# A change to a kernel

A Trainium2 kernel in Tile. Each change is traced through the code before it is run; then its result is given, and at the end why.

## The inputs

From the reference program:

~~~python
D_MODEL = 1024
BATCH = 1
SEQ = 512
DEPTH = 1
N_META = 16
POOL_WIDTH = D_MODEL // 2
POOL_WINDOWS = (2, 4, 8, 16)
POOL_GROUP = POOL_WIDTH // len(POOL_WINDOWS)
N_HEADS = 8
HEAD_DIM = 64
ATTN_WIDTH = N_HEADS * HEAD_DIM
Q_BLOCK = 128
RMS_EPS = 1e-6
IN_SIZES = (POOL_WIDTH, POOL_WIDTH, ATTN_WIDTH, ATTN_WIDTH, ATTN_WIDTH, ATTN_WIDTH, N_HEADS, D_MODEL, D_MODEL)
N_IN = 2 * POOL_WIDTH + 4 * ATTN_WIDTH + N_HEADS + 2 * D_MODEL
N_HEADS_2 = D_MODEL // HEAD_DIM
N_SB_HEADS = N_HEADS_2 // 2
N_CA_HEADS = N_HEADS_2 - N_SB_HEADS
D_SB = N_SB_HEADS * HEAD_DIM
D_CA = N_CA_HEADS * HEAD_DIM
D_IN = 3 * D_SB + 3 * D_CA
D_FF = 4 * D_MODEL
CHUNK = 64
LEFT_CHUNKS = 8
BAND = (LEFT_CHUNKS + 1) * CHUNK
REL_CLIP = 128
N_REL = 2 * REL_CLIP + 1
EPS = 1e-6
NEG_INF = -1e30
_drawn_inputs = setup_inputs
def setup_inputs(seed=0):
    out = dict(first_inputs(seed))
    for name, value in second_inputs(seed + 1).items():
        if name != "x":
            out[name + "_2"] = value
    return out
def setup_inputs(seed=0):
    import zlib
    import numpy as np
    out = dict(_drawn_inputs(seed))
    spreads = {}
    factors = {'meta_tokens': 3.465,
     'norm_g': 6.23,
     'final_norm_g': 2.872,
     'g_norm1_2': 8.0,
     'g_q_2': 8.0,
     'g_k_2': 8.0,
     'rel_bias_2': 8.0,
     'g_norm2_2': 8.0,
     'b_ada_2': 3.408}
    for name, (base, spread) in spreads.items():
        noise = np.random.default_rng([zlib.crc32(name.encode()), seed]).standard_normal(out[name].shape)
        drawn = base * np.exp(spread * noise) if base else spread * noise
        out[name] = __import__('jax').numpy.asarray(drawn.astype(out[name].dtype))
    for name, factor in factors.items():
        out[name] = (out[name] * factor).astype(out[name].dtype)
    return out
~~~

## The kernel

This version passes the check below. Parts that the changes do not touch are left out, as marked.

~~~python
from contextlib import ExitStack
import concourse.bass as bass
import concourse.tile as tile
from concourse import mybir
from concourse._compat import with_exitstack
from concourse.masks import make_identity
F32 = mybir.dt.float32
F32R = mybir.dt.float32r
AF = mybir.ActivationFunctionType
OP = mybir.AluOpType
AX = mybir.AxisListType
PSUM = bass.MemoryType.PSUM
D = 1024
S = 512
NM = 16
NP = S + NM
KT = D // 128
FF = 4 * D
NEG = -1e30
# ... lines 20 to 28 stand in the diff
def hybrid_then_adaln_block(ctx, tc, a, out, tap=None):
    nc = tc.nc
    pe, act, dve, pool, sp = nc.tensor, nc.scalar, nc.vector, nc.gpsimd, nc.sync
    consts = ctx.enter_context(tc.tile_pool(name="consts", bufs=1))
    wts = ctx.enter_context(tc.tile_pool(name="wts", bufs=1))
    resid = ctx.enter_context(tc.tile_pool(name="resid", bufs=1))
    hpool = ctx.enter_context(tc.tile_pool(name="hpool", bufs=1))
    small = ctx.enter_context(tc.tile_pool(name="small", bufs=1))
    pbank = ctx.enter_context(tc.tile_pool(name="pbank", bufs=1, space=PSUM))
# ... lines 38 to 68 stand in the diff
        step = width if step is None else step
        return bass.AP(tensor=x.tensor, offset=x.offset + r0 * width + c0, ap=[[step, n], [1, ncols]])
    def wcols(x, width, c0, ncols, kt=KT, r0=0):
        return bass.AP(tensor=x.tensor, offset=x.offset + r0 * width + c0,
                       ap=[[width, 128], [128 * width, kt], [1, ncols]])
    def bcast(x, off, n, parts=128):
        return bass.AP(tensor=x.tensor, offset=x.offset + off, ap=[[0, parts], [1, n]])
    lo_turn = [0]
    def lo_of(dst, raw, hi, eng=None):
        (eng or pool).tensor_tensor(dst, raw, f(hi), op=OP.subtract)
    def split(dst_hi, dst_lo, raw, eng=None):
        act.copy(dst_hi, raw)
        lo_of(dst_lo, raw, dst_hi, eng)
    def weights(aps, shape, hi=None, lo=None):
        raw = wts.tile([128] + shape, F32, name="wr", tag="wr", bufs=4)
        if len(aps) == 1:
            sp.dma_start(raw, aps[0])
        else:
            n = shape[0] // len(aps)
            for i, x in enumerate(aps):
                sp.dma_start(raw[:, i * n:(i + 1) * n, :], x)
        if hi is None:
            hi = wts.tile([128] + shape, F32R, name="wh", tag="wh", bufs=3)
            lo = wts.tile([128] + shape, F32R, name="wl", tag="wl", bufs=3)
        lo_turn[0] += 1
        split(hi, lo, raw, dve if lo_turn[0] % 4 == 0 else pool)
        return hi, lo
    def mm3(ps, lh, ll, rh, rl, start, stop):
# ... lines 97 to 115 stand in the diff
    pool.memset(ones_f, 1.0)
    nones = consts.tile([128, 128], F32R, name="nones")
    dve.tensor_scalar(nones, ones_f, -1.0, None, op0=OP.mult)
    sel = consts.tile([104, 8], F32R, name="sel")
    dve.memset(f(sel), 0.0)
    for q in (0, 32, 64, 96):
        dve.tensor_scalar(sel[q:q + 8, :], ident[q:q + 8, q:q + 8], -1.0, None, op0=OP.mult)
    NV = 78
    V_G1, V_G2, V_PS, V_BA, V_C, V_GQ, V_GK = 0, 8, 16, 20, 68, 76, 77
    vc = consts.tile([128, NV], F32, name="vc")
    mod = consts.tile([128, 48], F32, name="mod")
    scl = consts.tile([128, 4, 8], F32, name="scl")
# ... lines 128 to 135 left out
        ps = bank()
# ... lines 137 to 140 left out
        act.activation(e, c, AF.Exp, scale=-1.0)
# ... lines 142 to 146 left out
    def ada(v, k):
        raw = wts.tile([128, D], F32, name="wr", tag="wr", bufs=4)
        sp.dma_start(raw, rows(a["w_ada_2"], 128 * k, 128, 6 * D, v * D, D))
        cs = vc[:, V_C + k:V_C + k + 1]
# ... lines 151 to 165 left out
        ps = bank()
# ... lines 167 to 174 left out
    xr = [resid.tile([128, D], F32, name="xr", tag="xr", bufs=4) for _ in range(4)]
    def sigmoid(dst, ps):
        act.activation(dst, ps, AF.Abs)
        act.activation(dst, dst, AF.Exp, scale=-1.0)
        act.activation(dst, dst, AF.Ln, bias=1.0)
        dve.scalar_tensor_tensor(dst, ps, 0.0, dst, op0=OP.min, op1=OP.subtract)
        act.activation(dst, dst, AF.Exp)
    todo = []
    def ada_step(n=1):
        for _ in range(n):
            if todo:
                ada(*todo.pop(0))
    work = ctx.enter_context(tc.tile_pool(name="work", bufs=1))
    dram = ctx.enter_context(tc.tile_pool(name="dram", bufs=1, space=bass.MemoryType.DRAM))
    BUFS = {"QK": 2, "PT": 3, "Y": 4, "V": 1, "T": 6, "Z": 2, "PTm": 2, "strip": 1, "Cm": 1, "yt": 1, "Vm": 1}
    def wt(shape, tag, dt=F32):
        return work.tile(shape, dt, name=tag, tag=tag, bufs=BUFS[tag])
    def gated(shape, tag, late, dt=F32):
        t = wt(shape, tag, dt)
        dve.tensor_copy(t[:, :1], late[:shape[0], :1])
        return t
    tri_f = wt([128, 128], "T")
    pool.affine_select(tri_f, ones_f, pattern=[[-1, 128]], base=0, channel_multiplier=1,
# ... lines 198 to 206 stand in the diff
    x_meta = wt([128, D], "PT")[:NM]
    sp.dma_start(x_meta, a["meta_tokens"])
    gnb = wt([128, D], "QK")
    sp.dma_start(xr[0], rows(a["x"], 0, 128, D, 0, D))
    sp.dma_start(gnb, bcast(a["norm_g"], 0, D))
    wv = {}
    wvt = {}
    def load_wv(i):
        n = 256 + 8 * i
        hi = wt([128, KT, n], "Y", F32R)
        lo = wt([128, KT, n], "Y", F32R)
# ... lines 218 to 226 left out
    for t in range(1, 4):
        sp.dma_start(xr[t], rows(a["x"], 128 * t, 128, D, 0, D))
        if t == 1:
            load_wv(1)
    bfb = sm([128, 8], "bfb", 1)
    sp.dma_start(bfb, bcast(a["b_forget"], 0, 8))
    hh = [hpool.tile([128, 4, NP], F32R, name="hh", tag="h", bufs=4) for _ in range(2)]
    hl = [hpool.tile([128, 4, NP], F32R, name="hl", tag="h", bufs=4) for _ in range(2)]
    def h_of(k, c0, n):
        return hh[k // 4][:, k % 4, c0:c0 + n], hl[k // 4][:, k % 4, c0:c0 + n]
    def first_norm(x, np_, c0):
# ... lines 238 to 244 stand in the diff
            for k in range(4):
                pe.transpose(ps[:, k, :np_], xn[:, 512 * b + 128 * k:512 * b + 128 * k + 128], ident[:np_, :np_])
            act.copy(hh[b][:, :, c0:c0 + np_], ps[:, :, :np_])
            dve.tensor_tensor(hl[b][:, :, c0:c0 + np_], ps[:, :, :np_], f(hh[b][:, :, c0:c0 + np_]),
                              op=OP.subtract)
    V = wt([128, 4, 512], "V")
    Vm = wt([NM, 512], "Vm")
    fl = sm([128, 5, 8], "fl", 1)
    dve.memset(fl, 0.0)
    def v_tile(t):
        c0, np_ = (0, NM) if t == 4 else (NM + 128 * t, 128)
        dst = Vm if t == 4 else V[:, t, :]
        for i in range(2):
            ps = bank()
            wh, wl = wv[i]
# ... lines 260 to 278 left out
    pool.affine_select(UT, UT, pattern=[[1, NP]], base=0, channel_multiplier=-1, compare_op=OP.is_ge, fill=0.0)
# ... lines 280 to 285 left out
    act.activation(ab, ab, AF.Exp, scale=-1.0)
    act.activation(ab, ab, AF.Ln, bias=1.0)
# ... lines 288 to 299 left out
    for src, c0, n in ((cm, 0, NM), (cr, NM, S)):
# ... lines 301 to 304 left out
    def mtile(c0, cols, src, width, out_cb):
        wh, wl = weights([wcols(src, width, c0, 128)], [KT, 128])
# ... lines 307 to 319 left out
    QK, SZ = {}, {}
    def w_in_tile(c0, cols, cb):
        return mtile(c0, cols, a["w_in"], IN_N, cb)
    def qk1(p):
        qk = wt([128, 2080], "QK", F32R)
        qh, ql, kh, kl = QK[p] = qk[:, 0:512], qk[:, 512:1024], qk[:, 1024:1552], qk[:, 1552:2080]
        def q_out(_, ps):
            act.activation(qh, ps, AF.Copy, scale=0.125)
            dve.scalar_tensor_tensor(ql, ps, 0.125, f(qh), op0=OP.mult, op1=OP.subtract)
        def k_out(i, ps):
            s = slice(264 * i, 264 * i + 264)
            act.copy(kh[:, s], ps[:, :264])
# ... lines 332 to 386 stand in the diff
            tm = ptj[:NM, i + 1, :] if i < 3 else bank()[:NM, :128]
            for j in range(i + 1):
                pe.transpose(ptj[:, j, :], x[:, NM + 128 * j:NM + 128 * j + 128], ident)
            pe.transpose(tm, x[:, :NM], ident)
            if i % 2:
                act.copy(PT[:, :i + 1, s], ptj[:, :i + 1, :])
                dve.tensor_copy(PTm[:, s], tm)
            else:
                dve.tensor_copy(PT[:, :i + 1, s], ptj[:, :i + 1, :])
                act.copy(PTm[:, s], tm)
            return 110 * (i + 2)
        def values(p):
# ... lines 399 to 405 stand in the diff
                    pe.matmul(po[64 * e:64 * e + 64, c0:], lhs, rhs, start=j < 0, stop=j == 3)
                yield 450 if j < 0 else 450 - 112 * j
            yt = wt([128, 512], "yt")
# ... lines 409 to 429 stand in the diff
        u = U[g] = wt([128, NP], "T")
        def out_cb(i, ps):
            act.copy(u[:, 264 * i:264 * i + 264], ps[:, :264])
        yield from w_in_tile(C_U + 128 * g, ALL, out_cb)
        prev, w = u, 1
        for q in range(g + 1):
            s = wt([128, NP], "T")
            pool.tensor_tensor(s[:, 2 * w - 1:], prev[:, 2 * w - 1:], prev[:, w - 1:NP - w], op=OP.add)
            prev, w = s, 2 * w
        pf = prev[:, NM:]
        dve.scalar_tensor_tensor(pf, pf, 1.0 / w, u[:, NM:], op0=OP.mult, op1=OP.subtract)
        pp = resid.tile([128, 2, 512], F32R, name="xp", tag="xr", bufs=4)
        U[g] = (pp[:, 0, :], pp[:, 1, :])
        split(*U[g], pf, dve)
    def zp(g):
        sz = resid.tile([128, 512], F32, name="xz", tag="xr", bufs=4)
        def out_cb(_, ps):
            sigmoid(sz, ps)
            dve.tensor_tensor(sz, sz, ps, op=OP.mult)
        yield from w_in_tile(C_ZP + 128 * g, REAL, out_cb)
        ps = bank()
        mm3(ps, PW[0][:, g, :], PW[1][:, g, :], *U[g], True, True)
        yield 650
        dve.scalar_tensor_tensor(sz, ps, vc[:, V_PS + g:V_PS + g + 1], sz, op0=OP.mult, op1=OP.mult)
# ... lines 454 to 464 stand in the diff
        for b, (c, yh, yl) in enumerate(((C_GP, yph, ypl), (C_GA, yah, yal))):
            sg = sgs[:, b, :]
# ... lines 467 to 485 stand in the diff
        pw = resid.tile([128, 2, 4, 128], F32R, name="pw", tag="xr", bufs=4)
# ... lines 487 to 502 stand in the diff
            t32 = tmp([128, 2, 256])
            for q in range(2):
                k = 2 * b + q
                for i, tt in enumerate(tts):
                    pe.transpose(ps[:, q, 128 * i:128 * i + 128], t[i][k // 4][:, 128 * (k % 4):128 * (k % 4) + 128], ident)
                if q:
                    act.activation(t32[:, q, :], ps[:, q, :], AF.Identity, scale=gcol[:, k:k + 1], bias=bcol[:, k:k + 1])
                else:
                    dve.tensor_scalar(t32[:, q, :], ps[:, q, :], gcol[:, k:k + 1], bcol[:, k:k + 1], op0=OP.mult, op1=OP.add)
# ... lines 512 to 526 stand in the diff
    gfb = wt([128, D], "V")
    sp.dma_start(gfb, bcast(a["final_norm_g"], 0, D))
# ... lines 529 to 559 stand in the diff
    for t in range(4):
        x = resid.tile([128, D], F32, name="xr", tag="xr", bufs=4)
        dve.tensor_copy(x[:, :1], f(mh[1][:, 1 + t // 2, :1]))
# ... lines 563 to 572 stand in the diff
    def load_gt(v, late):
        gtp[v] = [gated([128, 512], "PTm", late) for _ in range(2)]
        for n in range(2):
            sp.dma_start(gtp[v][n], bcast(a["b_ada_2"], v * D + 512 * n, 512))
    w_in2 = a["w_in_2"]
    late = f(mh[1][:, 1, :1])
    idbd = gated([128, 256], "Cm", late, F32R)
    identr, bd = idbd[:, :128], idbd[:, 128:]
    dve.memset(f(bd), 0.0)
    dve.tensor_copy(identr, ident)
    for q in range(2):
        dve.tensor_copy(bd[64 * q:64 * q + 64, 64 * q:64 * q + 64], ones_f[64 * q:64 * q + 64, :64])
# ... lines 585 to 591 left out
    MX = [None, None]
    def v2_weights(c):
        vh, vl = wt([128, KT, 256], "Y", F32R), wt([128, KT, 256], "Y", F32R)
        base = (1024, 1280, 2560, 2816)[c]
# ... lines 596 to 599 left out
    def v2_tile(c, t, w):
        ps = bank()
        for k in range(KT):
            h, l = h_of(k, 128 * t, 128)
            mm3(ps[:, :256], h, l, w[0][:, k, :], w[1][:, k, :], k == 0, k == KT - 1)
            yield 325
        act.copy(V2[t][:, 256 * c:256 * c + 256], ps[:, :256])
    def v2_chunk(c):
        pss = [bank() for _ in range(4)]
        base = (1024, 1280, 2560, 2816)[c]
        for kk in range(2):
            wh, wl = weights([wcols(w_in2, 3 * D, base, 256, 4, 512 * kk)], [4, 256])
            for t in range(4):
                for q in range(4):
                    k = 4 * kk + q
                    h, l = h_of(k, 128 * t, 128)
                    mm3(pss[t][:, :256], h, l, wh[:, q, :], wl[:, q, :], k == 0, k == KT - 1)
                    yield 325
# ... lines 618 to 630 stand in the diff
    def w_in2_tile(c0, cb):
        return mtile(c0, [(0, 512)], w_in2, 3 * D, cb)
    def qk2_sb(p):
        qk = wt([128, 2048], "QK", F32R)
        qh, ql, kh, kl = QK2[p] = [qk[:, 512 * i:512 * i + 512] for i in range(4)]
        def q_out(_, ps):
            act.activation(qh, ps, AF.Copy, scale=0.125)
            dve.scalar_tensor_tensor(ql, ps, 0.125, f(qh), op0=OP.mult, op1=OP.subtract)
# ... lines 639 to 678 stand in the diff
            n = 512 - 128 * j
            for e in range(2):
                hc = slice(128 * p + 64 * e, 128 * p + 64 * e + 64)
                pe.matmul(po[64 * e:64 * e + 64, 128 * j:], V2[j][:, hc], W[e][:, WOFF[j]:WOFF[j] + n],
# ... lines 683 to 689 stand in the diff
        def first(p, j, e):
            qh, ql, kh, kl = QK2[p]
            r = slice(64 * e, 64 * e + 64)
            if j == 3:
                st[p, e] = (wt([128, 1408], "Y", F32R), wt([128, 1408], "Y", F32R), wt([128, 1280], "PT"))
                for x in st[p, e][:2]:
                    pool.memset(f(x[:, 1152:1280]), 0.0)
            sh, sl, _ = st[p, e]
            c0 = 128 * j
            n = 512 - c0
            cN = min(c0, 256)
# ... lines 701 to 713 left out
        def second(p, j, e):
            sh, sl, WT = st[p, e]
            ps = Z.pop((p, j, e))
            c0, n = 128 * j, 512 - 128 * j
            t = 0
            for part in (sh, sl):
                for j2 in range(3, j - 1, -1):
                    d0 = min(128 * j2, 256)
                    t += (512 - d0) / 2.4
                    pe.matmul(ps[:, d0:], ntri if j2 == j else nones, part[:, SOFF[j2]:SOFF[j2] + 512 - d0],
                              start=False, stop=part is sl and j2 == j, skip_group_check=True)
# ... lines 725 to 741 stand in the diff
        st, P = {}, {}
        def scores(p, i, e):
            qh, ql, kh, kl = QK2[4 + p]
            r = slice(64 * e, 64 * e + 64)
            h = 2 * p + e
            if i == 0:
                bs = gated([128, 512], "Z", QK2[4 + p][3].bitcast(F32))
                sp.dma_start(bs, rows(a["band"], 128 * h, 128, 512, 0, 512))
                pool.memset(bs[:64, 448:], NEG)
                st[p, e] = (bs, wt([128, 1280], "PT"))
            bs = st[p, e][0]
            L = 128 * (i + 1)
            N = max(L, 256)
# ... lines 755 to 757 left out
            nmx, sums = sm([128, 1], "nmx"), sm([128, 1], "sums")
# ... lines 759 to 764 left out
        def turn(p, i, e):
            x = P.pop((p, i, e))
            PT = st[p, e][1]
            pt = bank().rearrange("p (j n) -> p j n", j=4)
            for j in range(i + 1):
                pe.transpose(pt[:, j, :], x[:, 128 * j:128 * j + 128], ident)
            for j in range(i + 1):
                o = WOFF[j] + 128 * (i - j)
                if (i + j) % 2:
                    act.copy(PT[:, o:o + 128], pt[:, j, :])
                else:
# ... lines 776 to 792 stand in the diff
        yield from attn_sb()
# ... lines 794 to 848 stand in the diff
    load_gt(5, us[1][0])
    hid = []
    for tag, n in [("PT", 1), ("V", 1), ("Y", 4), ("h", 2)]:
        for _ in range(n):
            t = wt([128, 4, 512], tag) if tag != "h" else hpool.tile([128, 4, 512], F32, name="hid", tag="h", bufs=4)
            hid += [t[:, q, :] for q in range(4)]
    def hid_out(ft, srcs):
        t1 = tmp([128, 512])
        n = 512 // len(srcs)
        for i, ps in enumerate(srcs):
            s = slice(n * i, n * i + n)
# ... lines 860 to 862 left out
    first = [weights([wcols(w1x, FF, 128 * ft, 128)], [KT, 128]) for ft in range(3)]
# ... lines 864 to 887 left out
    held = []
    for ft in range(32):
        ws = weights([rows(a["w2_2"], 128 * ft, 128, D, 0, D)], [D])
# ... lines 891 to 909 left out
def kernel(**inputs):
# ... lines 911 to 917 left out
    aps = {n: nc.dram_tensor(f"in_{n}_dram", x.shape, mybir.dt.from_np(x.dtype), kind="ExternalInput").ap()
# ... lines 919 to 924 left out
~~~

## The check

Each version is built for the chip and then run in the instruction-level simulator with its race detector on. The run must end, and the outputs must be finite and agree with the reference within bounds. A version can fail by a data race, a semaphore race, a deadlock, NaN or inf, wrong values, a read of memory that it has not written, or a refusal by the build. The simulator fills memory that was never written with NaN and refuses most reads of bytes that still belong to an earlier tile. Tile gives a tile its slot at its first write; tiles of one tag take their slots in the order in which the code first writes them, while other ready work may be reordered; a deadlock over slots is found when the kernel is built. The race detector takes semaphore waits and drains, with what follows from them, as order. Queue order serves between TensorE's matmuls and transposes, except in the row-tile case below; on another engine it does not order a compute instruction's write after an earlier compute instruction's read, whatever the distance. It also counts as data races, when nothing orders them, two engines on one PSUM bank and 32-partition quadrant, reads included; two matmuls from different row tiles of one tiling mode into one bank and quadrant; and two Pool instructions in which different Q7 cores both read or both write the same 16 partitions, the cores being counted from each operand's start partition. A wait on an engine's compute instruction covers its earlier compute instructions. Most reads of SBUF or PSUM bytes last written under another tensor's name are refused, padding included.

## Change 1, to the kernel above

~~~diff
--- before.py
+++ after.py
@@ -20,9 +20,12 @@
 EPS = 1e-6
 IN_N = 5128
 C_U, C_ZP, C_Q, C_K, C_V, C_ZA, C_F, C_GP, C_GA = 0, 512, 1024, 1536, 2048, 2560, 3072, 3080, 4104
-RATIO1 = 2.0
-RATIO2 = 1.1
+SHARE1 = 0.5
+SHARE2 = 0.9
 LAG_SB = 2
+LAT_SM = 2600.0
+LAT_SB = 4000.0
+LAT_PV = 1000.0
 def f(ap):
     return ap.bitcast(F32)
 @with_exitstack
@@ -38,31 +41,41 @@
     def bank():
         return pbank.tile([128, 512], F32, name="ps", tag="ps", bufs=8)
     ctx.enter_context(tc.manual_schedule(engines={mybir.EngineType.PE}))
-    done = set()
-    def weave(one, two, ratio):
-        streams, spent, need = [one, two], [0.0, 0.0], [None, None]
-        live = [True, True]
+    done = {}
+    clk = [0.0]
+    def mark(name, late=2200.0):
+        done[name] = clk[0] + late
+    def at(t):
+        return ("@", t)
+    def ripe_at(need):
+        if need is None:
+            return 0.0
+        return need[1] if need[0] == "@" else done.get(need, float("inf"))
+    def weave(*streams):
+        share, streams = [x[0] for x in streams], [x[1] for x in streams]
+        n = len(streams)
+        spent, need, live = [0.0] * n, [None] * n, [True] * n
         while any(live):
-            first = 0 if spent[0] * ratio <= spent[1] else 1
-            for q in (first, 1 - first):
-                if live[q] and (need[q] is None or need[q] in done):
-                    break
-            else:
-                raise AssertionError(f"streams wait for {need}")
+            up = [q for q in range(n) if live[q]]
+            ready = [q for q in up if ripe_at(need[q]) <= clk[0]]
+            if not ready:
+                clk[0] = min(ripe_at(need[q]) for q in up)
+                assert clk[0] < float("inf"), need
+                continue
+            q = min(ready, key=lambda q: spent[q] / share[q])
             need[q] = None
             try:
                 got = next(streams[q])
             except StopIteration:
                 live[q] = False
-                spent[q] = float("inf")
                 continue
-            if isinstance(got, (str, tuple)):
+            if isinstance(got, tuple):
                 need[q] = got
             else:
                 spent[q] += got
+                clk[0] += got
     def run(gen):
-        for got in gen:
-            assert not isinstance(got, (str, tuple)) or got in done, got
+        weave((1.0, gen))
     def sm(shape, name, bufs=4):
         return small.tile(shape, F32, name=name, tag=name, bufs=bufs)
     def rows(x, r0, n, width, c0, ncols, step=None):
@@ -97,19 +110,18 @@
         pe.matmul(ps, lh, rh, start=start, stop=False)
         pe.matmul(ps, lh, rl, start=False, stop=False)
         pe.matmul(ps, ll, rh, start=False, stop=stop)
-    def rstd(ss, n, name, parts=128):
-        w = ss.shape[1]
-        ms, y, t = sm([128, w], "rs_m")[:parts], sm([128, w], "rs_y")[:parts], sm([128, w], "rs_t")[:parts]
-        r = sm([128, w], "rs_r", 4)[:parts]
-        dve.tensor_scalar(ms, ss, 1.0 / n, EPS, op0=OP.mult, op1=OP.add)
-        act.activation(y, ms, AF.Ln)
+    def rstd(r, ss, n):
+        parts = ss.shape[0]
+        ms, y, t = (sm([128, 1], x)[:parts] for x in ("rs_m", "rs_y", "rs_t"))
+        dve.tensor_scalar(ms, ss, -0.5 / n, -0.5 * EPS, op0=OP.mult, op1=OP.add)
+        act.activation(y, ss, AF.Ln, scale=1.0 / n, bias=eps_c[:parts])
         act.activation(y, y, AF.Exp, scale=-0.5)
-        dve.tensor_tensor(t, y, y, op=OP.mult)
-        dve.tensor_tensor(t, t, ms, op=OP.mult)
-        dve.tensor_scalar(t, t, -0.5, 1.5, op0=OP.mult, op1=OP.add)
-        dve.tensor_tensor(r, y, t, op=OP.mult)
+        dve.tensor_scalar(t, y, y, ms, op0=OP.mult, op1=OP.mult)
+        dve.scalar_tensor_tensor(r, t, 1.5, y, op0=OP.add, op1=OP.mult)
         return r
     act.preload_act_table_set("natural_log_exp_and_others")
+    eps_c = consts.tile([128, 1], F32, name="eps_c")
+    pool.memset(eps_c, EPS)
     ident = consts.tile([128, 128], F32, name="ident")
     make_identity(nc, ident)
     ones_f = consts.tile([128, 128], F32, name="ones_f")
@@ -198,9 +210,9 @@
                        compare_op=OP.is_ge, fill=0.0)
     ntri = consts.tile([128, 128], F32R, name="ntri")
     dve.tensor_scalar(ntri, tri_f, -1.0, None, op0=OP.mult)
-    strip = wt([128, 512], "strip")
+    strip = wt([128, NP], "strip")
     pool.memset(strip, 0.0)
-    pool.affine_select(strip, strip, pattern=[[-1, 512]], base=384, channel_multiplier=1,
+    pool.affine_select(strip, strip, pattern=[[-1, NP]], base=384 + NM, channel_multiplier=1,
                        compare_op=OP.is_ge, fill=NEG)
     Cm = wt([104, NP], "Cm", F32R)
     dve.memset(f(Cm), 0.0)
@@ -238,7 +250,7 @@
         xn = wt([128, D], "PT")[:np_]
         ss = sm([128, 1], "ss")[:np_]
         act.activation(xn, x, AF.Square, accum_out=ss)
-        r = rstd(ss, D, "n0", np_)
+        r = rstd(sm([128, 1], "rs_r")[:np_], ss, D)
         dve.scalar_tensor_tensor(xn, x, r, gnb[:np_], op0=OP.mult, op1=OP.mult)
         for b in range(2):
             ps = bank().rearrange("p (k n) -> p k n", k=4)
@@ -332,55 +344,46 @@
             dve.tensor_tensor(kl[:, s], ps[:, :264], f(kh[:, s]), op=OP.subtract)
         yield from w_in_tile(C_Q + 128 * p, REAL, q_out)
         yield from w_in_tile(C_K + 128 * p, ALL, k_out)
-        done.add(("qk", p))
+        mark(("qk", p))
     def za(p):
         def out_cb(_, ps):
             SZ[p] = wt([128, 512], "Z")
             sigmoid(SZ[p], ps)
             dve.tensor_tensor(SZ[p], SZ[p], ps, op=OP.mult)
         yield from w_in_tile(C_ZA + 128 * p, REAL, out_cb)
-        done.add(("za", p))
+        mark(("za", p))
     def attn1():
         units = [(p, i, e) for p in range(4) for i in range(4) for e in range(2)]
         st, P = {}, {}
-        def head_start(p):
-            qh, ql, kh, kl = QK[p]
-            for e in range(2):
-                r, c = slice(64 * e, 64 * e + 64), slice(64 * e, 64 * e + 40)
-                cs = sel[c, 2 * p + e:2 * p + e + 1].to_broadcast([40, 128])
-                ps = bank()
-                smv = ps[:, :64].rearrange("p (u m) -> p u m", u=4)
-                for i in range(4):
-                    mm3(smv[:, i, :], qh[r, 128 * i:128 * i + 128], ql[r, 128 * i:128 * i + 128], kh[r, :NM], kl[r, :NM],
-                        True, False)
-                    pe.matmul(smv[:, i, :], cs, Cm[c, :NM], start=False, stop=True)
-                neg, mmx = sm([128, 4, NM], "sms", 2), sm([128, 4], "mmx", 4)
-                dve.tensor_scalar(neg, smv, -1.0, None, op0=OP.mult)
-                dve.tensor_reduce(mmx, smv, axis=AX.X, op=OP.max, negate=True)
-                st[p, e] = (neg, mmx, wt([128, 4, 512], "PT"), wt([NM, 512], "PTm"))
         def scores(p, i, e):
             qh, ql, kh, kl = QK[p]
             r, c = slice(64 * e, 64 * e + 64), slice(64 * e, 64 * e + 40)
             cs = sel[c, 2 * p + e:2 * p + e + 1].to_broadcast([40, 128])
-            neg, mmx = st[p, e][:2]
-            L = 128 * (i + 1)
-            N = max(L, 256)
-            ps = bank()
-            mm3(ps[:, :N], qh[r, 128 * i:128 * i + 128], ql[r, 128 * i:128 * i + 128],
-                kh[r, NM:NM + N], kl[r, NM:NM + N], True, False)
-            pe.matmul(ps[:, :N], cs, Cm[c, NM:NM + N], start=False, stop=True)
+            if i == 0:
+                st[p, e] = (wt([128, 4, 512], "PT"), wt([NM, 512], "PTm"))
+            L = NM + 128 * (i + 1)
             x = P[p, i, e] = wt([128, NP], "T")
             nmx, sums = sm([128, 1], "nmx"), sm([128, 1], "sums")
-            dve.tensor_copy(x[:, :NM], neg[:, i, :])
-            dve.tensor_tensor_reduce(x[:, NM:NM + L], ps[:, :L], strip[:, 384 - 128 * i:512], scale=-1.0,
-                                     scalar=mmx[:, i:i + 1], op0=OP.add, op1=OP.min, accum_out=nmx)
-            act.activation(x[:, :NM + L], x[:, :NM + L], AF.Exp, scale=-1.0, bias=nmx, accum_out=sums)
+            t, low = 0, 3.0e38
+            for c0, n in ((0, L),) if i < 3 else ((0, 264), (264, 264)):
+                N = max(n, 256)
+                ps = bank()
+                mm3(ps[:, :N], qh[r, 128 * i:128 * i + 128], ql[r, 128 * i:128 * i + 128],
+                    kh[r, c0:c0 + N], kl[r, c0:c0 + N], True, False)
+                pe.matmul(ps[:, :N], cs, Cm[c, c0:c0 + N], start=False, stop=True)
+                m0 = 384 - 128 * i + c0
+                dve.tensor_tensor_reduce(x[:, c0:c0 + n], ps[:, :n], strip[:, m0:m0 + n], scale=-1.0,
+                                         scalar=low, op0=OP.add, op1=OP.min, accum_out=nmx)
+                if c0 == 0 and i == 3:
+                    low, nmx = nmx, sm([128, 1], "nmx")
+                t += 4 * N / 2.4
+            act.activation(x[:, :L], x[:, :L], AF.Exp, scale=-1.0, bias=nmx, accum_out=sums)
             dve.reciprocal(sums, sums)
-            dve.tensor_scalar(x[:, :NM + L], x[:, :NM + L], sums, None, op0=OP.mult)
-            return 4 * N / 2.4
+            dve.tensor_scalar(x[:, :L], x[:, :L], sums, None, op0=OP.mult)
+            return t
         def turn(p, i, e):
             x = P.pop((p, i, e))
-            PT, PTm = st[p, e][2:]
+            PT, PTm = st[p, e]
             pt = bank()
             ptj = pt.rearrange("p (j n) -> p j n", j=4)
             s = slice(128 * i, 128 * i + 128)
@@ -399,7 +402,7 @@
             po = bank()
             for j in range(-1, 4):
                 for e in range(2):
-                    PT, PTm = st[p, e][2:]
+                    PT, PTm = st[p, e]
                     hc = slice(128 * p + 64 * e, 128 * p + 64 * e + 64)
                     c0 = max(j, 0) * 128
                     lhs, rhs = (Vm[:, hc], PTm) if j < 0 else (V[:, j, hc], PT[:, j, c0:])
@@ -409,21 +412,23 @@
             dve.tensor_tensor(yt, po, SZ[p], op=OP.mult)
             split(yah[:, p, :], yal[:, p, :], yt, dve)
         LAG = 2
+        ripe = {}
         for n in range(len(units) + LAG + 1):
             if n < len(units):
                 p, i, e = units[n]
                 if i == 0 and e == 0:
                     yield ("qk", p)
-                    head_start(p)
-                    yield 800
                 yield scores(p, i, e)
+                ripe[n] = clk[0] + LAT_SM
             if 0 <= n - LAG < len(units):
+                yield at(ripe[n - LAG])
                 yield turn(*units[n - LAG])
             m = n - LAG - 1
             if m >= 0 and m % 8 == 7:
+                yield at(clk[0] + LAT_PV)
                 yield ("za", m // 8)
                 yield from values(m // 8)
-        done.add("attn1")
+        mark(("attn1",), 2500.0)
     PW = []
     U = {}
     def u_tile(g):
@@ -454,11 +459,6 @@
         split(yph[:, g, :], ypl[:, g, :], sz, dve)
     mh, ml = [], []
     def ups(m):
-        if m == 0:
-            yield "attn1"
-        if m % 4 == 0:
-            mh.append(wt([128, 4, 512], "QK", F32R))
-            ml.append(wt([128, 4, 512], "PT", F32R))
         up = weights([wcols(a["w_up_pool"], D, 128 * m, 128, 4), wcols(a["w_up_attn"], D, 128 * m, 128, 4)], [8, 128])
         parts = []
         sgs = resid.tile([128, 2, 512], F32, name="xs", tag="xr", bufs=4)
@@ -467,19 +467,26 @@
             yield from w_in_tile(c + 128 * m, REAL, lambda _, ps, sg=sg: sigmoid(sg, ps))
             parts.append(sg)
         for b, (c, yh, yl) in enumerate(((C_GP, yph, ypl), (C_GA, yah, yal))):
+            if m == 0 and b:
+                yield ("attn1",)
             ps = bank()
             for k in range(4):
                 mm3(ps, up[0][:, 4 * b + k, :], up[1][:, 4 * b + k, :], yh[:, k, :], yl[:, k, :], k == 0, k == 3)
                 yield 650
             dve.tensor_tensor(parts[b], ps, parts[b], op=OP.mult)
+        if m % 4 == 0:
+            mh.append(wt([128, 4, 512], "QK", F32R))
+            ml.append(wt([128, 4, 512], "PT", F32R))
         mf = parts[1]
         dve.tensor_tensor(mf, parts[0], parts[1], op=OP.add)
         split(mh[m // 4][:, m % 4, :], ml[m // 4][:, m % 4, :], mf, dve)
     def dense1():
         for p in range(4):
             yield from za(p)
+            ada_step()
             if p < 3:
                 yield from qk1(p + 1)
+                ada_step(2)
         raw = wts.tile([128, 4, 128], F32, name="wr", tag="wr", bufs=4)
         sp.dma_start(raw, bass.AP(tensor=a["pool_w"].tensor, offset=a["pool_w"].offset,
                                   ap=[[128, 128], [128 * 128, 4], [1, 128]]))
@@ -487,16 +494,20 @@
         PW[:] = [pw[:, 0], pw[:, 1]]
         split(*PW, raw, dve)
         yield from u_tile(0)
+        ada_step()
         for g in range(4):
             if g < 3:
                 yield from u_tile(g + 1)
+                ada_step()
             yield from zp(g)
+            ada_step()
         for m in range(8):
             yield from ups(m)
             ada_step(2)
-    todo += [(v, k) for v in (0, 1) for k in range(8)]
+    todo += [(v, k) for v in (0, 1, 3, 4) for k in range(8)]
     run(qk1(0))
-    weave(attn1(), dense1(), RATIO1)
+    weave((SHARE1, attn1()), (1.0, dense1()))
+    ada_step(32)
     def col_norm(tts, t, hh_, hl_, gcol, bcol):
         for b in range(4):
             ps = bank().rearrange("p (k n) -> p k n", k=2)
@@ -512,15 +523,32 @@
             o = (slice(None), slice((2 * b) % 4, (2 * b) % 4 + 2), slice(128 * tts[0], 128 * tts[0] + 256))
             act.copy(hh_[b // 2][o], t32)
             dve.tensor_tensor(hl_[b // 2][o], t32, f(hh_[b // 2][o]), op=OP.subtract)
-    def rows_pass(tts, w, mh_, ml_):
+    CACHED = (4, 5, 6, 7)
+    def rows_mm(pss, tts, w, k, ml_of, start, stop):
+        for i, tt in enumerate(tts):
+            c = slice(128 * tt, 128 * tt + 128)
+            h, l = ml_of(k)
+            for n in range(2):
+                s = slice(512 * n, 512 * n + 512)
+                mm3(pss[i][n], h[:, c], l[:, c], w[0][:, s], w[1][:, s], start, stop)
+    def rows_weights(w, k, kept=None, tags=None):
+        hi = lo = None
+        if k in CACHED and kept is not None:
+            q = (k - 4) // 2
+            if k % 2 == 0:
+                kept[q] = (wt([128, 2, D], tags[2 * q], F32R), wt([128, 2, D], tags[2 * q + 1], F32R))
+            hi, lo = kept[q][0][:, k % 2, :], kept[q][1][:, k % 2, :]
+        return weights([rows(w, 128 * k, 128, D, 0, D)], [D], hi, lo)
+    def rows_second(tts, w, of, kept, middle):
         pss = [[bank(), bank()] for _ in tts]
-        for k in range(KT):
-            wh, wl = weights([rows(w, 128 * k, 128, D, 0, D)], [D])
-            for i, tt in enumerate(tts):
-                c = slice(128 * tt, 128 * tt + 128)
-                for n in range(2):
-                    s = slice(512 * n, 512 * n + 512)
-                    mm3(pss[i][n], mh_[k // 4][:, k % 4, c], ml_[k // 4][:, k % 4, c], wh[:, s], wl[:, s], k == 0, k == KT - 1)
+        order = CACHED + (0, 1, 2, 3)
+        for n, k in enumerate(order):
+            q = (k - 4) // 2
+            ws = (kept[q][0][:, k % 2, :], kept[q][1][:, k % 2, :]) if k in CACHED else rows_weights(w, k)
+            rows_mm(pss, tts, ws, k, of, n == 0, n == KT - 1)
+            clk[0] += 2560
+            if n == 5:
+                middle()
         return pss
     h2h = [hpool.tile([128, 4, 512], F32R, name="h2h", tag="h", bufs=4) for _ in range(2)]
     h2l = [hpool.tile([128, 4, 512], F32R, name="h2l", tag="h", bufs=4) for _ in range(2)]
@@ -529,31 +557,28 @@
     def tmp(shape):
         return wt(shape, "T")
     def joint_norm(tts, pss):
-        ss = sm([128, 8], "jn", 2)
         us = []
         for i, tt in enumerate(tts):
             x = xr[tt]
+            ss = [sm([128, 1], f"jn{q}", 2) for q in range(4)]
+            r1, r2 = sm([128, 1], "jr1", 2), sm([128, 1], "jr2", 2)
             u = [wt([128, 512], "PTm" if i else "Z") for _ in range(2)]
             for n in range(2):
                 s = slice(512 * n, 512 * n + 512)
                 dve.tensor_tensor(x[:, s], pss[i][n], x[:, s], op=OP.add)
-                act.activation(u[n], x[:, s], AF.Square, accum_out=ss[:, 2 * n + i:2 * n + i + 1])
+                act.activation(u[n], x[:, s], AF.Square, accum_out=ss[n])
                 dve.tensor_tensor(x[:, s], x[:, s], gfb[:, s], op=OP.mult)
-                act.activation(u[n], x[:, s], AF.Square, accum_out=ss[:, 4 + 2 * n + i:5 + 2 * n + i])
+                act.activation(u[n], x[:, s], AF.Square, accum_out=ss[2 + n])
+            dve.tensor_tensor(ss[0], ss[0], ss[1], op=OP.add)
+            dve.tensor_tensor(ss[2], ss[2], ss[3], op=OP.add)
+            rstd(r1, ss[0], D)
+            dve.tensor_scalar(ss[2], ss[2], r1, r1, op0=OP.mult, op1=OP.mult)
+            rstd(r2, ss[2], D)
+            for n in range(2):
+                dve.tensor_scalar(u[n], x[:, 512 * n:512 * n + 512], r1, r2, op0=OP.mult, op1=OP.mult)
             us.append(u)
-        dve.tensor_tensor(ss[:, 0:2], ss[:, 0:2], ss[:, 2:4], op=OP.add)
-        dve.tensor_tensor(ss[:, 4:6], ss[:, 4:6], ss[:, 6:8], op=OP.add)
-        r1 = rstd(ss[:, 0:2], D, "n1")
-        for q in range(2):
-            dve.tensor_tensor(ss[:, 4:6], ss[:, 4:6], r1, op=OP.mult)
-        r2 = rstd(ss[:, 4:6], D, "n2")
-        for i, tt in enumerate(tts):
-            for n in range(2):
-                dve.tensor_scalar(us[i][n], xr[tt][:, 512 * n:512 * n + 512], r1[:, i:i + 1], r2[:, i:i + 1],
-                                  op0=OP.mult, op1=OP.mult)
-        for i, tt in enumerate(tts):
-            dve.tensor_scalar(xr[tt], xr[tt], r1[:, i:i + 1], None, op0=OP.mult)
-            sp.dma_start(y1_d[128 * tt:128 * tt + 128, :], xr[tt])
+            dve.tensor_scalar(x, x, r1, None, op0=OP.mult)
+            sp.dma_start(y1_d[128 * tt:128 * tt + 128, :], x)
         return us
     y1_d = dram.tile([S, D], F32, name="y1_d")
     xr = []
@@ -563,10 +588,15 @@
         sp.dma_start(x, rows(a["x"], 128 * t, 128, D, 0, D))
         xr.append(x)
     hts = ((0, 1), (2, 3))
-    pss = rows_pass(hts[0], a["w_out"], mh, ml)
+    kept = {}
+    def m_of(k):
+        return mh[k // 4][:, k % 4, :], ml[k // 4][:, k % 4, :]
+    pss = [[bank(), bank()] for _ in range(2)]
+    for k in range(KT):
+        rows_mm(pss, hts[0], rows_weights(a["w_out"], k, kept, ["Y"] * 4), k, m_of, k == 0, k == KT - 1)
     us = joint_norm(hts[0], pss)
-    pss = rows_pass(hts[1], a["w_out"], mh, ml)
-    col_norm(hts[0], us, h2h, h2l, scl[:, 0, :], mod[:, 0:8])
+    pss = rows_second(hts[1], a["w_out"], m_of, kept,
+                      lambda: col_norm(hts[0], us, h2h, h2l, scl[:, 0, :], mod[:, 0:8]))
     us = joint_norm(hts[1], pss)
     if tap: tap("y1", xr[2]); tap("h2", f(h2h[1][:, 1, :])); tap("mrg", f(mh[0][:, 2, :]))
     hh, hl = h2h, h2l
@@ -618,13 +648,20 @@
                 if kk:
                     act.copy(V2[t][:, 256 * c:256 * c + 256], pss[t][:, :256])
     vw = [v2_weights(0), v2_weights(1)]
+    w_in2_0 = [weights([wcols(w_in2, 3 * D, c0, 128)], [KT, 128]) for c0 in (0, 512)]
+    pq0 = [bank(), bank()]
+    def qk0_half(q):
+        for i in range(2):
+            for k in range(KT):
+                h, l = h_of(k, 256 * q, 256)
+                mm3(pq0[i][:, 256 * q:256 * q + 256], w_in2_0[i][0][:, k, :], w_in2_0[i][1][:, k, :], h, l, k == 0, k == KT - 1)
+                yield 325
     for c in range(2):
         for t in range(2):
             run(v2_tile(c, t, vw[c]))
+    run(qk0_half(0))
     col_norm(hts[1], us, h2h, h2l, scl[:, 0, :], mod[:, 0:8])
-    for c in range(2):
-        for t in range(2, 4):
-            run(v2_tile(c, t, vw[c]))
+    run(qk0_half(1))
     SOFF = (0, 512, 896, 1152)
     WOFF = (0, 512, 896, 1152)
     QK2 = {}
@@ -639,40 +676,47 @@
         def k_out(_, ps):
             act.copy(kh, ps)
             dve.tensor_tensor(kl, ps, f(kh), op=OP.subtract)
-        yield from w_in2_tile(128 * p, q_out)
-        yield from w_in2_tile(512 + 128 * p, k_out)
-        done.add(("qk2", p))
-    def qk2_ca(p):
-        qk = wt([128, 2048], "QK", F32R)
-        QK2[4 + p] = [qk[:, 512 * i:512 * i + 512] for i in range(4)]
-        pend = []
-        for i in range(2):
-            hi, lo = QK2[4 + p][2 * i:2 * i + 2]
-            sq = wt([128, 512], "T")
-            sqs = [wt([128, 512], "T", F32R) for _ in range(2)]
-            hold = []
-            def out_cb(_, ps):
-                hold.append(ps)
-                act.activation(sq, ps, AF.Square)
-                split(sqs[0], sqs[1], sq, dve)
-            yield from w_in2_tile(1536 + 512 * i + 128 * p, out_cb)
-            pend.append((hold[0], sq, sqs, hi, lo, i))
-            if i:
-                ada_step(2)
-            for ps, sq, sqs, hi, lo, i in pend[:1]:
+        if p == 0:
+            q_out(0, pq0[0])
+            k_out(0, pq0[1])
+        else:
+            yield from w_in2_tile(128 * p, q_out)
+            yield from w_in2_tile(512 + 128 * p, k_out)
+        mark(("qk2", p))
+    def qk2_ca():
+        last = None
+        for n in range(9):
+            if n < 8:
+                p, i = n // 2, n % 2
+                if i == 0:
+                    qk = wt([128, 2048], "QK", F32R)
+                    QK2[4 + p] = [qk[:, 512 * j:512 * j + 512] for j in range(4)]
+                sqs = [wt([128, 512], "PTm", F32R), wt([128, 512], "T", F32R)]
+                hold = []
+                def out_cb(_, ps):
+                    hold.append(ps)
+                    act.activation(f(sqs[1]), ps, AF.Square)
+                    split(sqs[0], sqs[1], f(sqs[1]), dve)
+                yield from w_in2_tile(1536 + 512 * i + 128 * p, out_cb)
+                if n < 7:
+                    ada_step()
+                now = (hold[0], sqs, *QK2[4 + p][2 * i:2 * i + 2], i, p, clk[0] + 2500)
+            if last:
+                ps, sq, hi, lo, i, p, ripe = last
+                yield at(ripe)
                 pn = bank()
-                yield 300
-                pe.matmul(pn, bd, sqs[0], start=True, stop=False)
-                pe.matmul(pn, bd, sqs[1], start=False, stop=True)
+                pe.matmul(pn, bd, sq[0], start=True, stop=False)
+                pe.matmul(pn, bd, sq[1], start=False, stop=True)
                 yield 432
-                r = sq
+                r = f(sq[0])
                 dve.tensor_scalar(r, pn, 1.0 / 64, EPS, op0=OP.mult, op1=OP.add)
                 act.activation(r, r, AF.Ln)
                 act.activation(r, r, AF.Exp, scale=-0.5)
                 dve.scalar_tensor_tensor(r, ps, vc[:, V_GQ + i:V_GQ + i + 1], r, op0=OP.mult, op1=OP.mult)
                 split(hi, lo, r, dve)
-            pend.clear()
-        done.add(("qk2", 4 + p))
+                if i:
+                    mark(("qk2", 4 + p), 4500.0)
+            last = now if n < 8 else None
     def pv2(p, W):
         po = bank()
         for j in range(4):
@@ -683,7 +727,7 @@
                           start=j == 0, stop=j == 3)
             yield 0.89 * n
         act.copy(MX[p // 4][:, p % 4, :], po)
-        done.add(("mx", p))
+        mark(("mx", p), 1500.0)
     def attn_sb():
         units = [(p, j, e) for p in range(4) for j in (3, 2, 1, 0) for e in range(2)]
         st, Z = {}, {}
@@ -725,17 +769,23 @@
             act.activation(WT[:, WOFF[j]:WOFF[j] + n], ps[:, c0:], AF.Exp)
             return t
         LAG = LAG_SB
+        ripe = {}
         for n in range(len(units) + LAG + 1):
             if n < len(units):
                 p, j, e = units[n]
                 if j == 3 and e == 0:
                     yield ("qk2", p)
                 yield first(p, j, e)
+                ripe[n] = clk[0] + LAT_SB
             if 0 <= n - LAG < len(units):
+                yield at(ripe[n - LAG])
                 yield second(*units[n - LAG])
             m = n - LAG - 1
             if m >= 0 and m % 8 == 7:
                 p = m // 8
+                yield at(clk[0] + LAT_PV)
+                if p == 0:
+                    yield ("v2sb",)
                 yield from pv2(p, [st[p, e][2] for e in range(2)])
     def attn_ca():
         units = [(p, i, e) for p in range(4) for i in range(4) for e in range(2)]
@@ -776,17 +826,21 @@
                     dve.tensor_copy(PT[:, o:o + 128], pt[:, j, :])
             return 110 * (i + 1)
         LAG = 2
+        ripe = {}
         for n in range(len(units) + LAG + 1):
             if n < len(units):
                 p, i, e = units[n]
                 if i == 0 and e == 0:
                     yield ("qk2", 4 + p)
                 yield scores(p, i, e)
+                ripe[n] = clk[0] + LAT_SM
             if 0 <= n - LAG < len(units):
+                yield at(ripe[n - LAG])
                 yield turn(*units[n - LAG])
             m = n - LAG - 1
             if m >= 0 and m % 8 == 7:
                 p = m // 8
+                yield at(clk[0] + LAT_PV)
                 yield from pv2(4 + p, [st[p, e][1] for e in range(2)])
     def attn2():
         MX[0] = wt([128, 4, 512], "V")
@@ -794,55 +848,72 @@
         MX[1] = wt([128, 4, 512], "Y")
         yield from attn_ca()
     def dense2():
+        for c in range(2):
+            for t in range(2, 4):
+                yield from v2_tile(c, t, vw[c])
+        mark(("v2sb",), 1000.0)
         for p in range(1, 4):
             yield from qk2_sb(p)
-            ada_step(2)
         for c in (2, 3):
             yield from v2_chunk(c)
-            ada_step(2)
-        for p in range(4):
-            yield from qk2_ca(p)
-            ada_step(2)
-    todo += [(v, k) for v in (2, 3, 4) for k in range(8)]
-    load_gt(2, f(h2l[1][:, 3, 384:385]))
+        yield from qk2_ca()
+        load_gt(2, f(QK2[7][3]))
+        ada_step(8)
+        yield from wo_first()
+    mxh, mxl = [], []
+    kept2 = {}
+    pss_o = []
+    def x_of(k):
+        return mxh[k // 4][:, k % 4, :], mxl[k // 4][:, k % 4, :]
+    def wo_first():
+        for dst in (mxh, mxl):
+            dst += [hpool.tile([128, 4, 512], F32R, name="mxs", tag="h", bufs=4) for _ in range(2)]
+        def mx_split(k):
+            yield ("mx", k)
+            split(*x_of(k), MX[k // 4][:, k % 4, :], dve)
+        pss_o.extend([[bank(), bank()] for _ in range(2)])
+        yield from mx_split(0)
+        for k in range(KT):
+            if k < 6:
+                yield from mx_split(k + 1)
+            elif k == 7:
+                yield from mx_split(7)
+                yield at(clk[0] + 1600)
+            rows_mm(pss_o, hts[0], rows_weights(a["w_o_2"], k, kept2, ["Y", "Y", "Y", "PT"]), k, x_of, k == 0, k == KT - 1)
+            yield 2560
+    todo += [(2, k) for k in range(8)]
     run(qk2_sb(0))
-    weave(attn2(), dense2(), RATIO2)
-    ada_step(24)
+    weave((SHARE2, attn2()), (1.0, dense2()))
     if tap: tap("sb1", MX[0][:, 1, :]); tap("ca1", MX[1][:, 1, :])
-    mxh = [hpool.tile([128, 4, 512], F32R, name="mxh", tag="h", bufs=4) for _ in range(2)]
-    mxl = [hpool.tile([128, 4, 512], F32R, name="mxl", tag="h", bufs=4) for _ in range(2)]
-    for k in range(8):
-        split(mxh[k // 4][:, k % 4, :], mxl[k // 4][:, k % 4, :], MX[k // 4][:, k % 4, :], dve)
     h3h = [wt([128, 4, 512], "QK", F32R) for _ in range(2)]
     h3l = [wt([128, 4, 512], "PT", F32R) for _ in range(2)]
     gt = gtp[2]
     def norm2(tts, pss):
-        ss = sm([128, 4], "n2", 2)
         us = []
         for i, tt in enumerate(tts):
             x = xr[tt]
+            ss = [sm([128, 1], f"jn{q}", 2) for q in range(2)]
+            r = sm([128, 1], "jr1", 2)
             u = [tmp([128, 512]) for _ in range(2)]
             for n in range(2):
                 s = slice(512 * n, 512 * n + 512)
                 dve.tensor_tensor(u[n], pss[i][n], gt[n], op=OP.mult)
                 dve.tensor_tensor(x[:, s], u[n], x[:, s], op=OP.add)
-                act.activation(u[n], x[:, s], AF.Square, accum_out=ss[:, 2 * n + i:2 * n + i + 1])
+                act.activation(u[n], x[:, s], AF.Square, accum_out=ss[n])
+            dve.tensor_tensor(ss[0], ss[0], ss[1], op=OP.add)
+            rstd(r, ss[0], D)
+            for n in range(2):
+                dve.tensor_scalar(u[n], x[:, 512 * n:512 * n + 512], r, None, op0=OP.mult)
             us.append(u)
-        dve.tensor_tensor(ss[:, 0:2], ss[:, 0:2], ss[:, 2:4], op=OP.add)
-        r = rstd(ss[:, 0:2], D, "n3")
-        for i, tt in enumerate(tts):
-            for n in range(2):
-                dve.tensor_scalar(us[i][n], xr[tt][:, 512 * n:512 * n + 512], r[:, i:i + 1], None, op0=OP.mult)
         return us
     xr = []
     for t in range(4):
         x = resid.tile([128, D], F32, name="xr", tag="xr", bufs=4)
         sp.dma_start(x, y1_d[128 * t:128 * t + 128, :])
         xr.append(x)
-    pss = rows_pass(hts[0], a["w_o_2"], mxh, mxl)
-    us = norm2(hts[0], pss)
-    pss = rows_pass(hts[1], a["w_o_2"], mxh, mxl)
-    col_norm(hts[0], us, h3h, h3l, scl[:, 2, :], mod[:, 24:32])
+    us = norm2(hts[0], pss_o)
+    pss = rows_second(hts[1], a["w_o_2"], x_of, kept2,
+                      lambda: col_norm(hts[0], us, h3h, h3l, scl[:, 2, :], mod[:, 24:32]))
     us = norm2(hts[1], pss)
     if tap: tap("x2", xr[2]); tap("h3", f(h3h[1][:, 1, :]))
     hh, hl = h3h, h3l
~~~

### Trace

1. Hunks in the diff's order.
 - Constants: RATIO1 and RATIO2 become SHARE1, SHARE2, LAT_SM, LAT_SB = 4000, LAT_PV.
 - `weave` becomes a scheduler driven by the clock `clk[0]`; `mark` and `at` set ripe times.
 - `rstd` takes its output tile and uses `eps_c`; new small tags `jn0..3`, `jr1`, `jr2`.
 - `strip` grows to [128, 528].
 - `attn1` loses `head_start`; `scores` covers the meta columns itself.
 - `ups` moves its `mh`/`ml` allocations; `dense1` gets more `ada_step` calls.
 - `rows_pass` splits into `rows_mm`, `rows_weights`, `rows_second`, with cached weights in tags "Y" and "PT".
 - `joint_norm` and `norm2` work per row tile.
 - Layer 2: `qk0_half` fills `pq0` (2 banks); `v2_tile` for t = 2, 3 moves into `dense2`; `qk2_ca` is one generator using "PTm" and "T"; `load_gt(2)` and the first `w_o_2` half move into `dense2`.

2. `rstd`. ms = -0.5·ss/n - 0.5·eps, y = exp(-0.5·ln(ss/n + eps)), t = y·y·ms, r = (t + 1.5)·y. This is the same Newton step as before. `pool.memset(eps_c, EPS)` is emitted before the first caller, so the bias operand has been written. The step closes.

3. `attn1` `scores`: is the mask still aligned? `strip` keeps 0 where 400 - m + row >= 0. With m = 384 - 128i + c this means c - 16 <= 128i + row, as causality with 16 meta keys needs. For i = 0, m0 = 384 and n = 144, ending at 528, the full width. For i = 1, N = 272. For i = 3 the slices are 0:264 and 264:528; `low, nmx = nmx, sm(...)` makes the first minimum the seed of the second. Each matmul has at most 400 columns, within a bank of 512 fp32. Values and bounds hold.

4. Slots of "PTm" (2) and "PT" (3) in `attn1`. First writes come in `turn`. At n = 10, turn(unit 8) is followed by values(0). The PTm copy of unit 8 waits for values(0), whose matmuls read only p = 0's tiles, so TensorE can advance past it. No cycle appears there.

5. `ada` in the two phases that the change touches. `todo` holds 32 entries in phase one; `dense1` calls 10 + 1 + 7 + 16 = 34 steps, so all are used. In phase two `qk2_ca` takes 7 steps for v = 2, then `load_gt(2)`, then the eighth. Whether k < 7 touches `gtp[2]` lies in lines 151 to 165, which are left out.

6. `rows_second` order: CACHED first with start at n == 0, then 0 to 3 with stop at n == 7. The cached index is q = (k - 4) // 2, guarded by `k in CACHED` before `kept[q]` is read. `kept` takes four Y tiles for `w_out`, last read by `rows_second`, before the layer-2 Y tiles. It closes.

7. Who holds "Y" at the second weave? BUFS gives `"Y": 4`. `vw = [v2_weights(0), v2_weights(1)]` takes `wt([128, KT, 256], "Y", F32R)` twice per call, so all four slots are held: vw[0] in two, vw[1] in two. Before the change all eight v2 tiles ran before `attn2`. Now only t = 0, 1 do; t = 2, 3 run in `dense2`:
 `for c in range(2): for t in range(2, 4): yield from v2_tile(c, t, vw[c])`.
 The last reader of vw[0] is the 16th step of `dense2`, the last reader of vw[1] the 32nd. Each step costs 325, so the 32nd ends at 10400 of dense time.

8. Does `attn_sb` ask for Y earlier? In `first` at j == 3: `st[p, e] = (wt([128, 1408], "Y", F32R), wt([128, 1408], "Y", F32R), ...)`, first written by `pool.memset(f(x[:, 1152:1280]), 0.0)`. Two slots for e = 0 and two for e = 1: four Y tiles for p = 0, while vw still holds all four.

9. The clock by hand, T being its value after `run(qk2_sb(0))`. For p = 0 that generator yields nothing and marks ("qk2", 0) at T + 2200. `attn2` yields that need at once. `dense2` runs 7 steps, reaching T + 2275, when attention is ripe with spent 0 against 2275 and is picked. It emits first(0,3,0), first(0,3,1) and first(0,2,0) in turn, since its spent/0.9 stays below dense's as long as the units are a few hundred each. ripe[0] is the end of the first unit plus 4000, ripe[1] the end of the second plus 4000. While attention waits, dense runs.

10. Unit 0: second(0,3,0) comes after dense has run about 2275 + 4000 less the two following units. At some 400 per unit that is about 17 steps, so vw[0]'s 16 are probably out and its two slots can serve e = 0. This narrow case may close.

11. Unit 1: second(0,3,1) is emitted at n = 3, once ripe[1] is reached. Dense can have run at most 2275 + 4000 plus one overshoot of 325 on each side, under 7000, or about 21 steps. That is short of 32, by a margin that does not depend on the unseen unit costs: larger units only leave dense less of the 4000. So on TensorE second(0,3,1) precedes v2_tile(1,3).

12. Can TensorE pass second(0,3,1) anyway? It issues `pe.matmul(ps[:, d0:], ntri if j2 == j else nones, part[:, SOFF[j2]:...])` with part = sh, sl of (0, e=1). Those bytes need a Y slot, which only vw[1]'s release can give, as the other pair belongs to e = 0 until its last second(0,0,0), later still. vw[1] is released after v2_tile(1,3), which stands behind second(0,3,1) in the order fixed by `tc.manual_schedule(engines={mybir.EngineType.PE})`. The scheduler may not move it. Is the new `yield ("v2sb",)` a guard? It stands only before pv2(0), at n = 10, long after n = 3. The cycle is: matmul waits for sh, sh for a slot, the slot for a later matmul.

13. Remaining places. MX[1] takes one Y after `attn_sb`, and `kept2` asks for three Y and one PT, with MX[1] held: four in all, consistent. `load_gt(2)` follows the last writer of QK2[7][3], and both PTm slots are free of `sq` by then. `mark(("qk2", 4 + p))` is set after emission, so it keeps the reads in `attn_ca` behind the writes in the code's order; only its 4500 is pacing, as Tile adds the real waits.

14. Weighing. The arithmetic, masks and new operands hold. The Y-slot cycle is fixed by the emitted TensorE order and would be met at build time, before any value is computed. Forecast: the build finds a deadlock over the "Y" slots at the start of `attn_sb`.

Verdict before the run: it deadlocks (chance of passing: 6 in 100).

### Result

The version deadlocked.

~~~text
DeadlockException: Deadlock detected!
Tile wh_4615 (needed by I-4617, InstTensorCopy from kernel.py::93) is waiting for a slot of tag 'wh' (without tag= or offset=, a tile's tag is its name) of pool 'wts' (bufs=3); all of that tag's slots are held by wh_4394, wh_4427, wh_4461.
Tile wr_5099 (needed by I-5100, InstDMACopy from kernel.py::98) is waiting for a slot of tag 'wr' (without tag= or offset=, a tile's tag is its name) of pool 'wts' (bufs=4); all of that tag's slots are held by wr_4613, wr_4690, wr_4844, wr_4924.
Tile xr_6538 (needed by I-6539, InstDMACopy from kernel.py::912) is waiting for a slot of tag 'xr' (without tag= or offset=, a tile's tag is its name) of pool 'resid' (bufs=4); all of that tag's slots are held by V2_3867, V2_3868, V2_3869, V2_3870.
Tile Y_4190 (needed by I-4205, InstTensorCopy from kernel.py::755) is waiting for a slot of tag 'Y' (without tag= or offset=, a tile's tag is its name) of pool 'work' (bufs=4); all of that tag's slots are held by Y_3881, Y_3882, Y_4173, Y_4174.
If the tiles on a line above must be live at the same time, raise bufs= for their tag or give some of them another tag.
  line 992, in kernel: with tile.TileContext(nc) as tc:
~~~

## Trying a fix

Steps 11 and 12 found it: `Y_4190` is the e = 1 tile that second(0,3,1) needs, `Y_3881` and `Y_3882` are vw[1], and `Y_4173` and `Y_4174` belong to e = 0. The v2sb wait must precede the first `second`, so that vw's last readers come first on TensorE.

~~~diff
--- before.py
+++ after.py
@@ -780,4 +780,6 @@
             if 0 <= n - LAG < len(units):
                 yield at(ripe[n - LAG])
+                if n == LAG:
+                    yield ("v2sb",)
                 yield second(*units[n - LAG])
             m = n - LAG - 1
@@ -785,6 +787,4 @@
                 p = m // 8
                 yield at(clk[0] + LAT_PV)
-                if p == 0:
-                    yield ("v2sb",)
                 yield from pv2(p, [st[p, e][2] for e in range(2)])
     def attn_ca():
~~~

All sixteen k-steps of each moved weight pair now precede every `second`, so all four Y slots come free. The three earlier `first` units hold three banks, and even four unevacuated v2 banks make seven of eight. The v2sb mark also precedes pv2(0). Risks are the shifted interleaving of QK slots and banks, and a fault hidden later, in `qk2_ca`, `wo_first` or the left-out `ada`. The slot counts recounted there fit, so passing is more likely than not. Chance of passing: 77 in 100.

The patched version was refused by the build.

~~~text
DOES NOT COMPILE: [INTERNAL_ERROR] [NCC_INLA001] Unhandled exception with message: === BIR verification failed ===
Reason: Instruction output is consumed by FP32r matmult I-5426 but is not rounded to FP32r
Instruction: I-5428
Opcode: TensorScalarPtr
Instruction Source: (TensorScalarPtr: I-5428)Source Kernel "kernel:"File "kernel.py",line 712
Output index: 0
Argument AP:
Access Pattern: [[512,128],[1,512]]
Offset: 0
Memory Location: {PTm_5346}@SB<0,218784>(128x2048)#Internal DebugInfo: <PTm_5346||[128, 512]>
[cut]
~~~

### A second try, on top of the first

The Y deadlock is gone: the build passed slot allocation and now refuses a second fault that it hid. I-5428 is a `TensorScalarPtr` writing `PTm_5346`, which FP32r matmul I-5426 reads; the text is cut after that. In `qk2_ca`, `sqs[0]` is the "PTm" F32R tile that `pe.matmul(pn, bd, sq[0], ...)` reads. The change's `r = f(sq[0])` lets `dve.tensor_scalar(r, pn, ...)` put unrounded F32 into it, and coming after the matmul does not excuse it. Formerly `sq` was a separate F32 tile. `act.activation(f(sqs[1]), ps, AF.Square)` is the same slip in the tile of the second matmul. Both need F32 storage that no matmul reads. Writing `r` as F32R would cost precision, and "PTm" has two slots for overlapping `sqs[0]`, so short-lived "T" tiles serve.

~~~diff
--- before.py
+++ after.py
@@ -696,6 +696,7 @@
                 def out_cb(_, ps):
                     hold.append(ps)
-                    act.activation(f(sqs[1]), ps, AF.Square)
-                    split(sqs[0], sqs[1], f(sqs[1]), dve)
+                    raw = wt([128, 512], "T")
+                    act.activation(raw, ps, AF.Square)
+                    split(sqs[0], sqs[1], raw, dve)
                 yield from w_in2_tile(1536 + 512 * i + 128 * p, out_cb)
                 if n < 7:
@@ -709,5 +710,5 @@
                 pe.matmul(pn, bd, sq[1], start=False, stop=True)
                 yield 432
-                r = f(sq[0])
+                r = wt([128, 512], "T")
                 dve.tensor_scalar(r, pn, 1.0 / 64, EPS, op0=OP.mult, op1=OP.add)
                 act.activation(r, r, AF.Ln)
~~~

No F32 result of `qk2_ca` lands in a matmul's tile any more, and the values stay the same. The risk is the six "T" slots. With three `x` tiles of `attn_ca`, the last `sqs[1]` and `raw` live, the new `sqs[1]` takes the sixth; `r` comes with at most four others live. Tile sizes do not grow. Left-out "T" uses, or another hidden fault in the later phases, remain possible, but the known counts close. Chance of passing: 80 in 100.

The patched version passed the check.

The first repair alone took away the deadlock and was then refused for the rounding; the last run confirms the two together. The second was not tested alone, and the patched version was not run on a chip. The patch cures both faults for the check. It gives up the overlap of the moved v2 tiles with the `second` units. "must precede the first `second`" is too strong: vw[0]'s slots serve the e = 0 pair, so by the slot count a wait before `second(0,3,1)` should do; that was not run. The T count guesses at left-out lines.

## Why change 1 failed

The deadlock follows from the slot count of tag "Y" and the TensorE order that `manual_schedule` fixes, as code and message show. Before the change all eight v2 tiles ran before `attn2`, so no reader of `vw` stood behind a `second`.

The second rule is the build's, stated in its message: a computed output that an FP32r matmul consumes has to be rounded to FP32r. The build objected although the write in `qk2_ca` stands after the matmul in the code. Before the change, the square and `r` used `sq`, an F32 tile apart from `sqs`. The Square written into `f(sqs[1])` was not named by the message; it was mended with the other, so whether it would be refused is not shown.

On a chip. The build stops while the instructions are being ordered, so no program exists and nothing reaches a chip.

The trace in hindsight. The forecast was right about the deadlock. Steps 7, 8 and 12 decided it: Y full with vw, and `second(0,3,1)` ahead of `v2_tile(1,3)` on TensorE.

Step 11 is false in "by a margin that does not depend on the unseen unit costs": `weave` picks the smallest `spent[q] / share[q]`, so units that cost enough before that point could let dense finish its 32 steps. The estimate of 21 steps rests on step 9's guess of a few hundred per unit; the costs of `first` stand in left-out lines.

Step 14 is false in "The arithmetic, masks and new operands hold": the build refused the new operand `r = f(sq[0])` once the cycle was gone. Step 13 looked at `qk2_ca` for slots and marks, but not for the type in which its tiles are written.

The message bears out step 10: it lists `Y_4173` and `Y_4174`, by their numbers the e = 0 pair, as holding slots, while of the vw tiles only vw[1]'s still hold theirs. Step 5 left `ada`'s use of `gtp[2]` open; the patched version passed with seven of those steps ahead of `load_gt(2)`, so that order did no harm.

To carry over. When readers of tiles that fill a tag are moved into a stream woven with another that takes the same tag, compare, in the fixed TensorE order, the last reader of each old tile with the first matmul that needs a new one. When a scratch tile is merged into an F32R tile that a matmul reads, check that each value computed into it is still rounded.
